# A change to a kernel

A Trainium2 kernel in raw Bass. Each change is traced through the code before it is run; then its result is given, and at the end why.

## The inputs

From the reference program:

~~~python
D_MODEL = 1024
BATCH = 1
SEQ = 256
DEPTH = 2
HEAD_DIM = 64
N_SB_HEADS = 12
SB_WIDTH = N_SB_HEADS * HEAD_DIM
N_MEM_HEADS = 4
MEM_WIDTH = N_MEM_HEADS * HEAD_DIM
MEM_TOKENS = 256
MIX_WIDTH = SB_WIDTH + MEM_WIDTH
POOL_WINDOWS = (2, 4, 8, 16)
N_POOL_GROUPS = len(POOL_WINDOWS)
POOL_WIDTH = SB_WIDTH
POOL_GROUP = POOL_WIDTH // N_POOL_GROUPS
D_FF = -(-8 * D_MODEL // (3 * 256)) * 256
SB_BLOCK = 128
N_A_LAYERS = DEPTH // 2
N_B_LAYERS = DEPTH - N_A_LAYERS
EPS = 1e-6
DEPTH_2 = 1
PLE_DIM = 256
RMS_EPS = 1e-6
A_HEAD_DIM = 64
A_HEADS = D_MODEL // 128
A_WIDTH = A_HEADS * A_HEAD_DIM
MOBA_BLOCK = 256
MOBA_TOPK = 3
Q_CHUNK = 16
REL_BUCKETS = 32
REL_MAX_EXACT = REL_BUCKETS // 2
REL_MAX_DIST = 128
B_HEAD_DIM = 64
B_HEADS = D_MODEL // 128
B_WIDTH = B_HEADS * B_HEAD_DIM
DECAY_RANK = 64
ICLR_RANK = 64
GN_EPS = 64e-5
A_COLS = 4 * A_WIDTH
RW_COLS = 4 * B_WIDTH + DECAY_RANK + ICLR_RANK
IN_COLS = A_COLS + RW_COLS + 2 * D_MODEL
_drawn_inputs = setup_inputs
def setup_inputs(seed=0):
    out = dict(first_inputs(seed))
    for name, value in second_inputs(seed + 1).items():
        if name != "x":
            out[name + "_2"] = value
    return out
def setup_inputs(seed=0):
    import zlib
    import numpy as np
    out = dict(_drawn_inputs(seed))
    spreads = {}
    factors = {'mem_norm': 8.0,
     'b_norm_mix': 6.059,
     'k_k_2': 13.474,
     'ln_x_b_2': 4.283,
     'kv_norm': 3.185,
     'b_norm_ffn': 4.811}
    for name, (base, spread) in spreads.items():
        noise = np.random.default_rng([zlib.crc32(name.encode()), seed]).standard_normal(out[name].shape)
        drawn = base * np.exp(spread * noise) if base else spread * noise
        out[name] = __import__('jax').numpy.asarray(drawn.astype(out[name].dtype))
    for name, factor in factors.items():
        out[name] = (out[name] * factor).astype(out[name].dtype)
    return out
~~~

## The kernel

This version passes the check below. Parts that the changes do not touch are left out, as marked.

~~~python
from contextlib import ExitStack
import numpy as np
import concourse.bass as bass
from concourse import mybir
from concourse.alu_op_type import AluOpType as ALU
ACT = mybir.ActivationFunctionType
F32 = mybir.dt.float32
F32R = mybir.dt.float32r
AX_X = mybir.AxisListType.X
P = 128
D = 1024
T = 256
KD = D // P
# ... lines 14 to 16 left out
FF = 2816
KF = FF // P
# ... lines 19 to 29 left out
U_GUA = 12
N_GU = KF
U_DNA = U_GUA + N_GU
# ... lines 33 to 55 left out
UNIT = 16 * P
DN_TILES = KF // 2
SLOTS = 4
# ... lines 59 to 74 left out
MASKS = ["strict_lower", "strict_upper", "upper", "pair_lower", "pair_upper",
# ... lines 76 to 98 left out
def program(nc, io, out):
    ctx = ExitStack()
    with ctx:
        def sem(name):
            return ctx.enter_context(nc.semaphore(name))
        def sb(name, shape, dt=F32, scope=None):
            return (scope or ctx).enter_context(nc.sbuf_tensor(name, shape, dt))
        hi = sb("hi", [P, SLOTS, UNIT], F32R)
        arrival = ExitStack()
        raw = sb("raw", [P, SLOTS, UNIT], F32, arrival)
        arrival.close()
        lo = sb("lo", [P, SLOTS, UNIT], F32R)
        X = sb("X", [P, KD, T])
# ... lines 112 to 121 left out
        ident = sb("ident", [P, P])
        ones = sb("ones", [P, P])
        rows_ = ExitStack()
        PR = sb("PR", [P, 2, 2, T], F32, rows_)
        PTS = sb("PTS", [P, 2, 2, T], F32, rows_)
        rows_.close()
        YBH = sb("YBH", [P, 4, T], F32R)
        YBL = sb("YBL", [P, 4, T], F32R)
        MX = sb("MX", [P, 2, 2])
        NM = sb("NM", [P, 2, 2])
# ... lines 132 to 139 stand in the diff
        nones = sb("nones", [P, P], F32, block1)
        ntri = sb("ntri", [P, P], F32, block1)
        before = sb("before", [P, 2 * P], F32, block1)
        notbefore = sb("notbefore", [P, 3 * P], F32, block1)
        GU = sb("GU", [P, 2, 2, T], F32, block1)
        SG = sb("SG", [P, 2, T], F32, block1)
        layer_a = ExitStack()
        MEM = sb("MEM", [P, KD, T], F32, layer_a)
        PADW = T + 16
        squares_ = ExitStack()
        SQ8 = sb("SQ8", [P, KD, T], F32, squares_)
        squares_.close()
# ... lines 152 to 156 left out
        layer_a.close()
# ... lines 158 to 161 left out
        layer_b = ExitStack()
# ... lines 163 to 168 left out
        layer_b.close()
        block1.close()
# ... lines 171 to 183 left out
        early = ExitStack()
# ... lines 185 to 188 left out
        early.close()
# ... lines 190 to 193 left out
        prep = ExitStack()
# ... lines 195 to 198 left out
        prep.close()
        mats = ExitStack()
        gram_a = ExitStack()
# ... lines 202 to 205 left out
        gram_a.close()
# ... lines 207 to 212 left out
        solve = ExitStack()
        RHS = sb("RHS", [P, 2, 4, P], F32, solve)
        solve.close()
        ST8 = sb("ST8", [P, 4, 2, HALF], F32, mats)
        GT = sb("GT", [P, 2, 2, HALF], F32, mats)
        MC = ACC[:, :, :].rearrange("p h (q c) -> p h q c", q=4)
        YQ = SQT
        mats.close()
        late = ExitStack()
        SIG = sb("SIG", [P, 2, 2, T], F32, late)
        late.close()
        ps = [ctx.enter_context(nc.psum_tensor(f"ps{i}", [P, 512], F32)) for i in range(6)]
# ... lines 225 to 236 stand in the diff
        eh_ready, el_ready = sem("eh_ready"), sem("el_ready")
        gate_in, silu_done, h_done = sem("gate_in"), sem("silu_done"), sem("h_done")
        sq_done, stat_done, rv_done, rs_done = sem("sq_done"), sem("stat_done"), sem("rv_done"), sem("rs_done")
        const_done = sem("const_done")
        plain_done = sem("plain_done")
        pool_chain, dve_chain, act_chain = sem("pool_chain"), sem("dve_chain"), sem("act_chain")
        att_logits, att_max, att_exp, att_norm = sem("att_logits"), sem("att_max"), sem("att_exp"), sem("att_norm")
        att_turned, att_copied, att_pv, att_out = sem("att_turned"), sem("att_copied"), sem("att_pv"), sem("att_out")
        pads_done, inv_done, pooled_done = sem("pads_done"), sem("inv_done"), sem("pooled_done")
# ... lines 246 to 290 left out
        def width(u):
            return DN_TILES * P if U_DNA <= u < U_DNA + N_DN or U_DNB <= u < U_DNB + N_DN else UNIT
        HEADS = {"mem_a": 0, "mem_b": 4, "own": 8}
        plan = [("consts",), ("mem_in",), ("split", 1), ("mem_sum",), ("split", 2), ("unit_mk", 0), ("x_in",), ("unit_mv", 1),
                ("split", 3), ("x_square",), ("table",), ("x_sum",), ("pads",), ("unit_mk", U_MEMB), ("split", 4),
                ("unit_qm", U_IN), ("split", 5), ("hi", 6)]
        plan += [("unit_pool", U_IN + 1), ("logits", 0), ("logits", 1), ("lo", 6, 0), ("soft", 0), ("soft", 1), ("lo", 6, 1),
                 ("norm", 0), ("norm", 1), ("hi", 7), ("pool", 0)]
        plan += [("unit_pool", U_IN + 2), ("turn", 0), ("logits", 2), ("lo", 7, 0), ("soft", 2), ("lo", 7, 1), ("norm", 2),
                 ("hi", 8), ("pool", 1)]
        plan += [("unit_pool", U_IN + 3), ("pv", 0), ("turn", 1), ("logits", 3), ("lo", 8, 0), ("soft", 3), ("lo", 8, 1),
                 ("norm", 3), ("hi", 9), ("pool", 2)]
        plan += [("unit_mv", U_MVB), ("pv", 1), ("turn", 2), ("lo", 9, 0), ("grouped", 0), ("lo", 9, 1), ("grouped", 1), ("pv", 2),
                 ("turn", 3), ("grouped", 2), ("pv", 3)]
# ... lines 305 to 355 left out
        first, then = recurrence(0), recurrence(1)
        for n, step in ((4, "gn"), (6, "gn2"), (8, "gn3"), (10, "gn4")):
            then[n].append((step, 0))
        own = {n: [] for n in range(len(first) * 2)}
# ... lines 360 to 366 left out
        slots = first + then
# ... lines 368 to 416 left out
        def _(sp):
# ... lines 418 to 439 left out
            sp.dma_start(X[:, :, :], io["x"]).then_inc(x_in, 16)
# ... lines 441 to 443 left out
            for u0, n, off in ((4, U_DNA - 4, 0), (U_DNA, N_DN, U_DNA), (U_K, U_DNB - U_K, N_DN),
# ... lines 445 to 448 left out
                w = DN_TILES * P if n == N_DN else UNIT
# ... lines 450 to 454 left out
            for t0, t1 in ((0, 2), (2, 4), (4, 6), (6, 7), (7, 8)):
                sp.wait_ge(out_ready, t1)
                sp.dma_start(out[:, t0:t1, :], X[:, t0:t1, :]).then_inc(stored, 16)
            sp.wait_ge(stored, 80)
        @block.tensor
        def _(pe):
            def half_ready(u, half):
                pe.wait_ge(hi_ready, u * 2 + 1 + half)
                pe.wait_ge(lo_ready, u * 2 + 1 + half)
            def bank_free(g):
                if not isinstance(g, int) or g >= 2:
                    pe.wait_ge(evac_done, g - 1)
            def product(dst, wh, wl, xh, xl, first, last):
# ... lines 468 to 473 stand in the diff
                in_pieces = isinstance(u, int) and u == U_MEMA
                for m in range(2):
                    if in_pieces:
                        pe.wait_ge(piece_hi, m + 1)
                        pe.wait_ge(piece_lo, m + 1)
                    else:
                        half_ready(u, m)
                    for k in range(KD):
                        if in_pieces and k == KD // 2:
# ... lines 483 to 486 left out
                        last = product(PROJ[gp][:, m * T:(m + 1) * T], hi[:, slot, c], lo[:, slot, c],
                                       rh[:, k0 + k, :], rl[:, k0 + k, :], m == 0 and k == 0, k == KD - 1)
                last.then_inc(unit_done, 1)
            def tokens(u, s, g, gp, rh, rl, k0=0, between=None):
# ... lines 491 to 493 left out
                for i in range(2):
                    if between is not None and i == 1:
                        between()
                    for k in range(KD):
# ... lines 498 to 500 left out
                        wh, wl = (w[:, slot, k * T:(k + 1) * T] for w in (hi, lo))
                        dst = PROJ[gp][:, i * T:(i + 1) * T]
                        nc.tensor.matmul(dst, xh, wh, start=(i == 0 and k == 0), stop=False, skip_group_check=True)
                        nc.tensor.matmul(dst, xh, wl, start=False, stop=False, skip_group_check=True)
                        last = nc.tensor.matmul(dst, xl, wh, start=False, stop=(k == KD - 1), skip_group_check=True)
# ... lines 506 to 516 left out
            def stats_both():
                pe.wait_ge(sq_done, 32)
                pe.wait_ge(rv_done, 5)
                nc.tensor.matmul(STAT[:, 0:T], ones[:, :], ACC[:, 1, :], start=True, stop=True, skip_group_check=True)
                for i in range(2):
                    last = nc.tensor.matmul(STAT[:, T + i:T + i + 1], ACC[:, 1, i * P:(i + 1) * P], ones[:, 0:1],
                                            start=False, stop=True, skip_group_check=True)
                last.then_inc(stat_done, 1)
            def stats(n, cols):
                if n == 6:
                    pe.wait_ge(plain_done, 1)
                    pe.wait_ge(rv_done, 6)
                    nc.tensor.matmul(STAT[:, 0:T], ones[:, :], ACC[:, 0, :], start=True, stop=True,
                                     skip_group_check=True).then_inc(stat_done, 1)
                    return
                need(pe, rv_done, n)
                if n < 2:
                    pe.wait_ge(sums_done, n + 1)
                    last = nc.tensor.matmul(STAT[:, 0:T], ones[:, :], ACC[:, n, :], start=True, stop=True,
                                            skip_group_check=True)
                    if n == 0:
                        for i in range(2):
                            last = nc.tensor.matmul(STAT[:, T + i:T + i + 1], ACC[:, 0, i * P:(i + 1) * P], ones[:, 0:1],
                                                    start=False, stop=True, skip_group_check=True)
# ... lines 541 to 543 left out
                nc.tensor.matmul(STAT[:, 0:T], ones[:, :], ACC[:, 0, :], start=True, stop=False, skip_group_check=True)
                last = nc.tensor.matmul(STAT[:, 0:T], ones[:, :], ACC[:, 1, :], start=False, stop=True, skip_group_check=True)
                if n == 7:
                    pe.wait_ge(y_sq, 4)
                    for m in (6, 7):
                        last = nc.tensor.matmul(STAT[:, 0:T], ones[:, :], SGT[:, m, :], start=False, stop=(m == 7),
                                                skip_group_check=True)
                if cols:
                    for i in range(2):
                        for b in range(2):
                            last = nc.tensor.matmul(STAT[:, T + i:T + i + 1], ACC[:, b, i * P:(i + 1) * P], ones[:, 0:1],
                                                    start=False, stop=(b == 1), skip_group_check=True)
# ... lines 556 to 564 left out
            def unit_mv(u):
                g = first_group(u)
                tokens(u, u % 4, g, g % 2, HH, HL, 8, (lambda: stats(0, True)) if u == 1 else None)
            def unit_qm(u):
# ... lines 569 to 571 left out
                else:
                    simple(HH, HL, 8, lambda u: from_e(8))(u)
            def unit_out(u):
# ... lines 575 to 579 left out
                simple(HH, HL, 0, lambda u: mixed if u == U_OUTA else None)(u)
            def half(u, n):
# ... lines 582 to 584 left out
                dst = PROJ[g % 2][:, n * T:(n + 1) * T]
                if u in V_UNITS:
                    for k in range(KD):
# ... lines 588 to 590 left out
                        wh, wl = (w[:, u % 4, k * T:(k + 1) * T] for w in (hi, lo))
                        nc.tensor.matmul(dst, xh, wh, start=(n == 0 and k == 0), stop=False, skip_group_check=True)
                        nc.tensor.matmul(dst, xh, wl, start=False, stop=False, skip_group_check=True)
                        last = nc.tensor.matmul(dst, xl, wh, start=False, stop=(k == KD - 1), skip_group_check=True)
                else:
                    half_ready(u, n)
                    for k in range(KD):
                        c = slice((n * KD + k) * P, (n * KD + k + 1) * P)
                        last = product(dst, hi[:, u % 4, c], lo[:, u % 4, c], HH[:, 8 + k, :], HL[:, 8 + k, :],
# ... lines 600 to 602 left out
            def out_part(j, m, n0, n1):
# ... lines 604 to 609 left out
                for n in range(n0, n1):
# ... lines 611 to 614 left out
                    last = product(PROJ[g % 2][:, m * T:(m + 1) * T], hi[:, u % 4, c], lo[:, u % 4, c],
                                   HH[:, t, :], HL[:, t, :], m == 0 and n == 0, n == 7)
                if m == 1 and n1 == 8:
                    last.then_inc(unit_done, 1)
            def gu(u0):
                layer = 0 if u0 == U_GUA else 1
                g0 = first_group(u0)
                channels(u0, u0 % 4, g0, g0 % 2, XH, XL, 0, from_x(8 + 16 * layer))
                stats(2 + 2 * layer, False)
                over_units(pe, u0 + 1, N_GU - 1, lambda u, s: channels(
                    u, s, u + (g0 - u0), (g0 + (s - u0)) % 2, XH, XL))
            def down(u0):
                layer = 0 if u0 == U_DNA else 1
                g0 = first_group(u0)
                def half(u, s):
                    h = (s - u0) % 2
                    turn = ((s - u0) % 4) // 2
                    if h == 0:
                        g = (u - u0) // 2 + g0 if isinstance(u, int) else None
                        if g is not None:
                            bank_free(g)
                        else:
                            pe.wait_ge(evac_done, half_i[0] * 2 + (g0 + turn - 1))
                    if h == 1:
                        pe.wait_ge(hl_ready, N_GU * (layer + 1))
                    for k in range(DN_TILES):
                        if k == 0:
                            half_ready(u, 0)
                        if k == 6:
# ... lines 644 to 651 stand in the diff
                with pe.Fori(0, N_DN // 4) as i:
                    half_i[0] = i
                    for j in range(4):
                        half(i * 4 + (u0 + j), (u0 + j) % 4)
            def first_k(u):
                return from_x(16) if u == U_K else None
            def operands(g):
                layer, h = divmod(g, 4)
                q = HALF * (h % 2)
                return (QM[q:q + HALF, h // 2, :], MK[q:q + HALF, layer, h // 2, :],
                        lambda sj: MV[:, layer, sj, h * HALF:(h + 1) * HALF], q)
            def logits(g):
# ... lines 664 to 669 left out
                for i in range(2):
                    for n in (g, g + 1):
                        Q, K, _, _ = operands(n)
                        last = nc.tensor.matmul(LOG[n % 2][:, i * T:(i + 1) * T], Q[:, i * P:(i + 1) * P], K,
                                                start=(i == 0), stop=True, skip_group_check=True)
                last.then_inc(att_logits, 2)
            def turn(g):
# ... lines 677 to 683 left out
            def values_of(g, bank):
                for sj in range(2):
                    for n in (g, g + 1):
                        _, _, values, q = operands(n)
                        last = nc.tensor.matmul(bank[q:q + HALF, 0:T], values(sj), PTS[:, n % 2, sj, :],
                                                start=(sj == 0), stop=(sj == 1), skip_group_check=True)
                last.then_inc(att_pv, 2)
            def pv(g):
                if g % 2:
                    pe.wait_ge(att_copied, g + 1)
                    need(pe, att_out, g // 2 - 1)
                    values_of(g - 1, OUTP[(g // 2) % 2])
            def grouped(b):
# ... lines 697 to 700 left out
                def pieces(bank, col, *parts):
                    for n in range(2):
                        for p0, p1, g, d0, d1 in parts:
                            last = nc.tensor.matmul(bank[p0:p1, col:col + T], WG[:, 2 * g + n, d0:d1],
                                                    src[g][:, 3 * g // 2 + n, 16:16 + T], start=(n == 0 and col == 0),
                                                    stop=(n == 1), skip_group_check=True)
# ... lines 707 to 711 left out
                bank = (LOG[0], LOG[1], OUTP[0])[b]
                for half in range(2):
# ... lines 714 to 716 left out
                    if t % 3 == 0:
                        last = pieces(bank, col, (0, P, g, 0, P))
                    elif t % 3 == 1:
                        last = pieces(bank, col, (0, HALF, g, P, 192), (HALF, P, g + 1, 0, HALF))
                    else:
                        last = pieces(bank, col, (0, P, g, HALF, 192))
                last.then_inc(grouped_done, 1)
            def blogits(g):
# ... lines 725 to 730 left out
                for i in range(2):
                    for n in both:
                        Q, K, _, _ = operands(n)
                        last = nc.tensor.matmul(memory_bank(n)[:, i * T:(i + 1) * T], Q[:, i * P:(i + 1) * P], K,
                                                start=(i == 0), stop=True, skip_group_check=True)
# ... lines 736 to 743 left out
            def out_bank(pair):
# ... lines 745 to 748 left out
                return OUTP[n % 2]
# ... lines 750 to 753 left out
            def sbz(h):
# ... lines 755 to 760 left out
                for own in (True, False):
                    for n in (h, h + 1):
                        q = HALF * (n % 2)
                        Q, K = QT[q:q + HALF, n // 2, :], KT[q:q + HALF, n // 2, :]
                        if own:
                            nc.tensor.matmul(z_bank(n)[:, 0:P], K[:, P:T], Q[:, P:T], start=True, stop=False,
                                             skip_group_check=True)
                        else:
                            last = nc.tensor.matmul(z_bank(n)[:, P:3 * P], K[:, 0:P], Q, start=False, stop=False,
                                                    skip_group_check=True)
                last.then_inc(sb_z, 2)
            def sbcum(h):
                pe.wait_ge(sb_sp, h + 1)
                z, s = z_bank(h), SP[:, h % 2, :]
                nc.tensor.matmul(z[:, 0:3 * P], ntri[:, :], s[:, :], start=False, stop=False, skip_group_check=True)
                nc.tensor.matmul(z[:, 2 * P:3 * P], nones[:, :], s[:, 0:P], start=False, stop=True,
                                 skip_group_check=True).then_inc(sb_cum, 1)
            def sbpv(pair):
                pe.wait_ge(sb_wt, 2 * pair + 2)
                pe.wait_ge(evac_done, first_group(V_UNITS[pair // 2]) + 1)
                bank = out_bank(f"s{pair}")
                for sj in range(2):
                    for h in (2 * pair, 2 * pair + 1):
                        q = HALF * (h % 2)
                        W, c = WT[:, h % 2, :], slice(h * HALF, (h + 1) * HALF)
                        if sj == 0:
                            nc.tensor.matmul(bank[q:q + HALF, 0:T], V[:, 0, c], W[:, P:3 * P], start=True, stop=False,
                                             skip_group_check=True)
                        else:
                            last = nc.tensor.matmul(bank[q:q + HALF, P:T], V[:, 1, c], W[:, 0:P], start=False, stop=True,
                                                    skip_group_check=True)
                last.then_inc(sb_pv, 2)
            def keep_busy(n):
                for _ in range(n):
                    nc.tensor.matmul(STAT[:, 0:P], ones[:, :], ones[:, :], start=True, stop=True, skip_group_check=True)
# ... lines 796 to 798 left out
            def table_():
                pe.wait_ge(buckets_in, 32)
                last = nc.tensor.matmul(LOG[0][0:8, 0:T], RB, OH, start=True, stop=True, skip_group_check=True)
# ... lines 802 to 808 left out
            def mm(dst, w, x, first=False, last=True):
                return nc.tensor.matmul(dst, w, x, start=first, stop=last, skip_group_check=True)
            def unit_rw(u):
                simple(XH, XL, 0, lambda u: from_x(32) if u == U_RW else None)(u)
            def fill(u, half, part=None):
                g = first_group(u)
                ks = range(KD) if part is None else range(part * KD // 2, (part + 1) * KD // 2)
                first = not part
                gate = U_GATE <= u < U_PA or U_QA <= u < U_VA or U_ZA <= u < U_GATE
                if gate:
                    if first:
# ... lines 820 to 822 left out
                    for k in ks:
                        c = slice((half * KD + k) * P, (half * KD + k + 1) * P)
                        last = product(PROJ[g % 2][:, half * T:(half + 1) * T], hi[:, u % 4, c], lo[:, u % 4, c],
                                       XH[:, k, :], XL[:, k, :], half == 0 and k == 0, k == KD - 1)
                elif U_VA <= u < U_ZA:
                    if first:
# ... lines 829 to 831 left out
                    for k in ks:
                        xh, xl = (r[:, k, half * P:(half + 1) * P] for r in (XH, XL))
                        wh, wl = (w[:, u % 4, k * T:(k + 1) * T] for w in (hi, lo))
                        dst = PROJ[g % 2][:, half * T:(half + 1) * T]
                        mm(dst, xh, wh, half == 0 and k == 0, False)
                        mm(dst, xh, wl, False, False)
                        last = mm(dst, xl, wh, False, k == KD - 1)
# ... lines 839 to 1221 left out
        def _(act):
            def split_hi(u, s, n):
# ... lines 1224 to 1230 left out
                nc.scalar.activation(hi[:, s, 0:h], raw[:, s, 0:h], ACT.Copy).then_inc(hi_ready, 1)
                if isinstance(u, int) and u == 1:
                    act.wait_ge(loaded[s], 16)
                nc.scalar.activation(hi[:, s, h:n], raw[:, s, h:n], ACT.Copy).then_inc(hi_ready, 1)
# ... lines 1235 to 1265 left out
            def mem_in_():
                nc.scalar.preload_act_table_set("sqrt_and_others")
                w = UNIT // 4
                def upper(n, into):
                    c = slice(n * w, (n + 1) * w)
                    nc.scalar.activation(hi[:, 0, c], raw[:, 0, c], ACT.Copy).then_inc(into, 1)
# ... lines 1272 to 1290 left out
            def x_square():
                act.wait_ge(sums_done, 1)
                nc.scalar.activation(SQ8[:, :, :], X[:, :, :], ACT.Square).then_inc(squared, 1)
# ... lines 1294 to 1310 left out
            def unit_out(u):
                layer = 0 if u < U_GUA else 1
# ... lines 1313 to 1316 left out
                for m in (2 * j, 2 * j + 1):
                    act.wait_ge(x_done, 16 * layer + m + 1)
                    split_tile(XH[:, m, :], X[:, m, :], vec[:, gain + m:gain + m + 1], xh_ready)
            def gu(u0):
                layer = 0 if u0 == U_GUA else 1
# ... lines 1322 to 1340 left out
            def down(u0):
                layer = 0 if u0 == U_DNA else 1
                def half(u, s, n, m):
                    if n:
                        split_hi(u + AHEAD, (s + AHEAD) % 4, n)
                    if (s - u0) % 2 == 1:
                        act.wait_ge(x_done, m + (8 + 16 * layer + 1))
# ... lines 1348 to 1381 left out
            def turn(g):
# ... lines 1383 to 1386 left out
            def pv(g):
                if g % 2:
                    act.wait_ge(att_pv, g + 1)
                    t = SBT + (g % 4) // 2
                    nc.scalar.activation(HH[:, t, :], OUTP[(g // 2) % 2][:, 0:T], ACT.Copy).then_inc(mh_ready, 1)
            def grouped(b):
                act.wait_ge(grouped_done, b + 1)
                bank = (LOG[0], LOG[1], OUTP[0])[b]
# ... lines 1395 to 1422 left out
            def bpv(g):
                if g % 2:
                    act.wait_ge(att_pv, g + 1)
                    n = PAIRS.index(f"m{(g - 4) // 2}")
                    nc.scalar.activation(HH[:, tile_of(n), :], OUTP[n % 2][:, 0:T], ACT.Copy).then_inc(mh_ready, 1)
# ... lines 1428 to 1440 left out
            def sbpv(pair):
                act.wait_ge(sb_pv, 2 * pair + 2)
                n = PAIRS.index(f"s{pair}")
                nc.scalar.activation(HH[:, tile_of(n), :], OUTP[n % 2][:, 0:T], ACT.Copy).then_inc(mh_ready, 1)
# ... lines 1445 to 1651 left out
            def unit_egate(u):
# ... lines 1653 to 1657 left out
                if j < 3:
                    act.wait_ge(unit_done, u + 1)
                    bank = PROJ[g % 2][:, :].rearrange("p (a b) -> p a b", a=2)
                    nc.scalar.activation(SIG[:, j % 2, :, :], bank, ACT.Sigmoid).then_inc(sig_done, 2)
# ... lines 1662 to 1685 left out
        def _(dve):
# ... lines 1687 to 1691 left out
            def split_lo(u, s, n):
                h = n // 2 if n == UNIT else 6 * P
                for half, (a, b) in enumerate(((0, h), (h, n))):
                    dve.wait_ge(hi_ready, u * 2 + 1 + half)
                    nc.vector.tensor_tensor(lo[:, s, a:b], raw[:, s, a:b], hi[:, s, a:b].bitcast(F32),
# ... lines 1697 to 1700 left out
            def bank_of(u):
                g = first_group(u)
                return PROJ[g % 2][:, :]
            def lower(dst, src, gain, upper):
                if gain is None:
                    return nc.vector.tensor_tensor(dst, src, upper.bitcast(F32), ALU.subtract)
                return nc.vector.scalar_tensor_tensor(dst, src, gain, upper.bitcast(F32), ALU.mult, ALU.subtract)
            def rstd(n, cols, eps=EPS):
# ... lines 1709 to 1711 left out
                link(nc.vector.tensor_scalar(RV[:, 0:w], STAT[:, 0:w], 1.0 / D, eps, ALU.mult, ALU.add))
# ... lines 1713 to 1724 left out
            def mem_in_():
                w = UNIT // 4
                def lower_weight(n, after, count, into):
                    c = slice(n * w, (n + 1) * w)
                    dve.wait_ge(after, count)
                    nc.vector.tensor_tensor(lo[:, 0, c], raw[:, 0, c], hi[:, 0, c].bitcast(F32), ALU.subtract).then_inc(into, 1)
                def tiles(k0, k1):
                    for k in range(k0, k1):
                        dve.wait_ge(eh_ready, k + 1)
                        c = VEC["mem_norm"] + k
                        lower(HL[:, 8 + k, :], MEM[:, k, :], vec[:, c:c + 1], HH[:, 8 + k, :]).then_inc(el_ready, 1)
# ... lines 1736 to 1741 left out
            def sum_of(n):
# ... lines 1743 to 1745 left out
                link(nc.vector.tensor_tensor(SQ8[:, 0:4, :], SQ8[:, 0:4, :], SQ8[:, 4:8, :], ALU.add))
                link(nc.vector.tensor_tensor(SQ8[:, 0:2, :], SQ8[:, 0:2, :], SQ8[:, 2:4, :], ALU.add))
                nc.vector.tensor_tensor(ACC[:, n, :], SQ8[:, 0, :], SQ8[:, 1, :], ALU.add).then_inc(sums_done, 1)
            def x_in_():
                for k in range(KD):
                    dve.wait_ge(xh_ready, k + 1)
                    c = VEC["a_norm_mix"] + k
                    lower(XL[:, k, :], X[:, k, :], vec[:, c:c + 1], XH[:, k, :]).then_inc(xl_ready, 1)
            def pads():
# ... lines 1755 to 1764 left out
                nc.vector.tensor_scalar(fnsq[:, :], fnsq[:, :], EPS, None, ALU.add)
# ... lines 1766 to 1791 left out
            def pool(j):
# ... lines 1793 to 1795 left out
                def add(dst, src, by, t0, t1):
                    link(nc.vector.tensor_tensor(dst[:, t0:t1, w], src[:, t0:t1, w], src[:, t0:t1, shifted(by)], ALU.add))
# ... lines 1798 to 1800 left out
                add(SA, UP, 1, t0, t1)
                add(SB, SA, 2, max(t0, 1), t1)
                if j > 0:
                    add(SA, SB, 4, max(t0, 3), t1)
                if j > 1:
                    add(SB, SA, 8, t0, t1)
# ... lines 1807 to 1815 left out
            def grouped(b):
                bank = (LOG[0], LOG[1], OUTP[0])[b]
                for t in (2 * b, 2 * b + 1):
                    dve.wait_ge(mh_ready, 2 * b + 3)
                    c = VEC["a_scale"] + t
                    lower(HL[:, t, :], bank[:, (t % 2) * T:(t % 2 + 1) * T], vec[:, c:c + 1], HH[:, t, :]).then_inc(ml_ready, 1)
                dve.wait_ge(ml_ready, 2 * b + 3)
                dve.sem_inc(grouped_free, 1)
            def unit_out(u):
                layer = 0 if u < U_GUA else 1
                j = u - (U_OUTA, U_OUTB)[layer]
                if layer == 0 and j == 0:
# ... lines 1828 to 1831 left out
                nc.vector.tensor_tensor(X[:, 2 * j, :], X[:, 2 * j, :], src[:, 0, :], ALU.add).then_inc(x_done, 1)
                nc.vector.tensor_tensor(X[:, 2 * j + 1, :], X[:, 2 * j + 1, :], src[:, 1, :], ALU.add).then_inc(x_done, 1)
                dve.wait_ge(x_done, 16 * layer + 2 * j + 2)
                dve.sem_inc(evac_done, 1)
                if j > 0:
                    xlower(layer, 2 * j - 2 if j < 3 else 6)
                if layer == 0 or j > 1:
                    ahead(u)
                if j == 2:
                    xlower(layer, 4)
            def xlower(layer, m0):
                gain = VEC[("a_norm_ffn", "b_norm_ffn")[layer]]
                for m in (m0, m0 + 1):
                    dve.wait_ge(xh_ready, 8 + 16 * layer + m + 1)
                    lower(XL[:, m, :], X[:, m, :], vec[:, gain + m:gain + m + 1], XH[:, m, :]).then_inc(xl_ready, 1)
            def gu(u0):
                layer = 0 if u0 == U_GUA else 1
                m0 = N_GU * layer
                g0 = first_group(u0)
                if layer == 0:
                    dve.wait_ge(table_stored, 16)
                def hidden_in(u, s):
                    dve.wait_ge(unit_done, u + 1)
                    src = PROJ[(g0 + (s - u0)) % 2][:, :].rearrange("p (a b) -> p a b", a=2)
# ... lines 1856 to 1859 left out
                def hidden_out(u, s):
# ... lines 1861 to 1865 left out
                    if isinstance(m, int):
                        d, a, c = HL[:, m, :], GU[:, b, 1, :], HH[:, m, :]
                    else:
                        d, a, c = HL[:, bass.ds(m, 1), :], GU[:, b, 1:2, :], HH[:, bass.ds(m, 1), :]
# ... lines 1870 to 1875 left out
                rstd(2 + 2 * layer, False)
                dve.wait_ge(rs_done, 3 + 2 * layer)
# ... lines 1878 to 1882 left out
            def down(u0):
                layer = 0 if u0 == U_DNA else 1
                g0 = first_group(u0)
                c = VEC["kv_norm"]
                gains = vec[:, c:c + KD] if layer == 0 else gfp[:, :]
                def tile(a, m):
                    if isinstance(m, int):
                        return a[:, m:m + 1] if a is gains else a[:, m:m + 1, :]
                    return a[:, bass.ds(m, 1)] if a is gains else a[:, bass.ds(m, 1), :]
                def half(u, s, n, m):
                    odd = (s - u0) % 2 == 1
                    turn = ((s - u0) % 4) // 2
# ... lines 1895 to 1902 stand in the diff
                    if n and not late:
                        split_lo(u + AHEAD, (s + AHEAD) % 4, n)
                    if odd:
                        dve.wait_ge(xh_ready, m + (16 + 16 * layer + 1))
                        nc.vector.scalar_tensor_tensor(tile(XL, m), tile(X, m), tile(gains, m), tile(XH, m).bitcast(F32),
                                                       ALU.mult, ALU.subtract).then_inc(xl_ready, 1)
                    if n and late:
                        split_lo(u + AHEAD, (s + AHEAD) % 4, n)
                with dve.Fori(0, N_DN // 4 - 1) as i:
                    for j in range(4):
                        half(i * 4 + (u0 + j), (u0 + j) % 4, DN_TILES * P, i * 2 + j // 2)
# ... lines 1914 to 1927 left out
            def esplit(part):
                c = VEC["b_norm_mix"]
                for k in range(4 * part, 4 * part + 4):
                    dve.wait_ge(eh_ready, 8 + k + 1)
                    lower(HL[:, 8 + k, :], X[:, k, :], vec[:, c + k:c + k + 1], HH[:, 8 + k, :]).then_inc(el_ready, 1)
# ... lines 1933 to 1946 left out
            def pv(g):
                if g % 2:
# ... lines 1949 to 1951 left out
                    lower(HL[:, t, :], OUTP[(g // 2) % 2][:, 0:T], None, HH[:, t, :]).then_inc(ml_ready, 1)
# ... lines 1953 to 1976 left out
            def lower_pair(pair):
# ... lines 1978 to 1980 left out
                lower(HL[:, t, :], OUTP[n % 2][:, 0:T], None, HH[:, t, :]).then_inc(ml_ready, 1)
# ... lines 1982 to 1986 left out
            def sblog(h):
# ... lines 1988 to 1990 left out
                link(nc.vector.scalar_tensor_tensor(S, z_bank(h)[:, 0:3 * P], 0.0, LG[:, h % 2, :], ALU.max, ALU.add))
                nc.vector.tensor_tensor(S[:, 0:2 * P], S[:, 0:2 * P], before[:, :], ALU.mult).then_inc(sb_sp, 1)
            def sbcum(h):
                dve.wait_ge(sb_cum, h + 1)
                nc.vector.tensor_tensor(SP[:, h % 2, :], z_bank(h)[:, 0:3 * P], notbefore[:, :], ALU.add).then_inc(sb_arg, 1)
# ... lines 1996 to 2015 left out
            def rw_first():
                nc.vector.memset(C[:, :, 0:1], 0.0)
                a, b = VEC["mu_shift_2"], VEC["k_a_2"]
                nc.vector.tensor_scalar(rest[:, 0:17], vec[:, a:a + 17], -1.0, 1.0, ALU.mult, ALU.add)
                nc.vector.tensor_scalar(rest[:, 17:21], vec[:, b:b + 4], -1.0, 1.0, ALU.mult, ALU.add).then_inc(rest_done, 1)
# ... lines 2021 to 2039 left out
            def split_half(u, half):
                if u < N_UNITS:
# ... lines 2042 to 2044 left out
                    nc.vector.tensor_tensor(lo[:, u % 4, part], raw[:, u % 4, part], hi[:, u % 4, part].bitcast(F32),
# ... lines 2046 to 2052 left out
            def fill(u, half, part=None):
# ... lines 2054 to 2079 left out
                else:
# ... lines 2081 to 2087 left out
                    nc.vector.tensor_tensor(a, halves(PROJ[(g + half) % 2][:, :]), a, ALU.mult).then_inc(evac_done, 1)
# ... lines 2089 to 2093 left out
            def shift(part):
# ... lines 2095 to 2097 left out
                for t in range(a, b):
                    last = nc.vector.scalar_tensor_tensor(C[:, t, 1:], C[:, t, 1:], rest[:, t:t + 1], SHT[:, t - a, :],
                                                          ALU.mult, ALU.add)
# ... lines 2101 to 2161 left out
            def madd(h):
# ... lines 2163 to 2167 left out
                nc.vector.tensor_tensor(PR[:, e, :, :], halves(ps[b][:, :]), BI[:, e, :, ::-1],
                                        ALU.add).then_inc(taken[b], 1)
# ... lines 2170 to 2201 left out
            def grams(g, wave):
# ... lines 2203 to 2210 left out
                if wave == 0:
# ... lines 2212 to 2218 left out
                    nc.vector.tensor_tensor(flat(MM), flat(MM), mask("eye", 8), ALU.add).then_inc(inverse_done, 1)
# ... lines 2220 to 2229 left out
            def level_n(g, lvl):
# ... lines 2231 to 2233 left out
                nc.vector.tensor_tensor(NN.rearrange("p h q c -> p h (q c)"), NN.rearrange("p h q c -> p h (q c)"), both[:, :, T:2 * T],
                                        ALU.add).then_inc(taken[NA], 1)
# ... lines 2236 to 2257 left out
            def sa(g):
                for hh, b in enumerate((NC, LOG1)):
                    full(b)
                    nc.vector.tensor_tensor(SAO[:, hh, :, :], quarters(ps[b][:, 0:T]), WU[:, hh, :, HALF:P],
                                            ALU.add).then_inc(taken[b], 1)
            def yt(g):
                skip(NB, NA)
            def gn(g):
                y = KK[:, 2 * g:2 * g + 2, :]
                full(GN)
                nc.vector.scalar_tensor_tensor(y, halves(ps[GN][:, :]), -1.0 / HALF, y, ALU.mult, ALU.add).then_inc(taken[GN], 1)
                dve.wait_ge(taken[GN], fills[GN])
                nc.vector.tensor_tensor(YQ[:, :, :], y, y, ALU.mult).then_inc(gn_sq, 1)
            def gn2(g):
                full(GN)
                nc.vector.tensor_scalar(NR[:, 0:8], ps[GN][:, 0:8], 1.0 / HALF, GN_EPS, ALU.mult, ALU.add).then_inc(taken[GN], 1)
# ... lines 2274 to 2292 left out
            def unit_pb(u):
                g = first_group(u)
                for half in range(2):
# ... lines 2296 to 2302 left out
                    nc.vector.tensor_tensor(b, halves(PROJ[(g + half) % 2][:, :]), b, ALU.mult).then_inc(evac_done, 1)
                    dve.wait_ge(evac_done, g + half + 1)
                    nc.vector.tensor_tensor(a, a, b, ALU.add).then_inc(merged, 1)
# ... lines 2306 to 2323 left out
            def post():
                dve.wait_ge(rs_done, 8)
                dve.wait_ge(h_ready, 8)
                def lower_of(m):
                    dve.wait_ge(xh_ready, 48 + m + 1)
                    lower(XL[:, m, :], X[:, m, :], None, XH[:, m, :]).then_inc(xl_ready, 1)
                for m in range(KD):
# ... lines 2331 to 2333 left out
                    nc.vector.tensor_tensor(X[:, m, :], X[:, m, :], SGT[:, 8 + m, :], ALU.add).then_inc(y_done, 1)
# ... lines 2335 to 2340 left out
            def unit_egate(u):
                j = u - U_EGATE
                dve.wait_ge(evac_done, first_group(u))
                for m0, m1 in ((0, 2),) if j < 3 else ((0, 1), (1, 2)):
# ... lines 2345 to 2350 left out
                    nc.vector.tensor_tensor(x, x, s, ALU.add).then_inc(out_ready, m1 - m0)
# ... lines 2352 to 2371 left out
        def _(pool):
# ... lines 2373 to 2405 left out
            def squares(n, m, src):
# ... lines 2407 to 2412 left out
                else:
                    link(nc.gpsimd.tensor_tensor(SQT[:, h, :], src, src, ALU.mult))
                    pool.wait_ge(sq_done, 8 * n + m)
                    nc.gpsimd.tensor_tensor(ACC[:, h, :], ACC[:, h, :], SQT[:, h, :], ALU.add).then_inc(sq_done, 1)
            def residual_both(base):
                for m in range(KD):
                    pool.wait_ge(x_done, base + m + 1)
# ... lines 2420 to 2427 left out
                    else:
                        link(nc.gpsimd.tensor_scalar(qf, q, f, None, ALU.mult))
                        pool.wait_ge(sq_done, 24 + m)
                        nc.gpsimd.tensor_tensor(ACC[:, 1, :], ACC[:, 1, :], qf, ALU.add).then_inc(sq_done, 1)
                        link(nc.gpsimd.tensor_tensor(ACC[:, 0, :], ACC[:, 0, :], q, ALU.add))
                pool.sem_inc(plain_done, 1)
            def residual(n, base):
                def tiles(*_):
                    for m in range(KD):
                        pool.wait_ge(x_done, base + m + 1)
# ... lines 2438 to 2443 left out
            def h_():
# ... lines 2445 to 2447 left out
                for m in range(KD):
                    c = VEC["final_norm"] + m
                    link(nc.gpsimd.tensor_scalar(X[:, m, :], X[:, m, :], vec[:, c:c + 1], None, ALU.mult))
                    nc.gpsimd.tensor_tensor(X[:, m, :], X[:, m, :], RS[:, 0, :], ALU.mult).then_inc(h_ready, 1)
# ... lines 2452 to 2466 left out
            def out2(u):
                if u == U_OUT2 + 3:
                    pool.wait_ge(stat_done, 7)
                    base = 32
                    for m in range(6):
# ... lines 2472 to 2475 left out
                        else:
                            pool.wait_ge(sq_done, base + m)
                            nc.gpsimd.tensor_tensor(a, a, q, ALU.add).then_inc(sq_done, 1)
# ... lines 2479 to 2554 left out
~~~

## The check

Each version is built for the chip and then run in the instruction-level simulator with its race detector on. The run must end, and the outputs must be finite and agree with the reference within bounds. A version can fail by a data race, a semaphore race, a deadlock, NaN or inf, wrong values, a read of memory that it has not written, or a refusal by the build. The simulator fills memory that was never written with NaN and refuses most reads of bytes that still belong to an earlier tile.

## Change 1, to the kernel above

~~~diff
--- before.py
+++ after.py
@@ -132,8 +132,8 @@
         SM = sb("SM", [P, 2, 2])
         RC = sb("RC", [P, 2, 2])
         block1 = ExitStack()
-        HH = sb("HH", [P, KF, T], F32R, block1)
-        HL = sb("HL", [P, KF, T], F32R, block1)
+        H2 = sb("H2", [P, 2, KF, T], F32R, block1)
+        HH, HL = H2[:, 0, :, :], H2[:, 1, :, :]
         MK = sb("MK", [P, 2, 2, T], F32, block1)
         MV = sb("MV", [P, 2, 2, T], F32, block1)
         QM = sb("QM", [P, 2, T], F32, block1)
@@ -225,12 +225,14 @@
         both = ctx.enter_context(nc.psum_tensor("ps67", [P, 2, 512], F32))
         ps += [both[:, 0, :], both[:, 1, :]]
         PROJ, STAT, LOG, TRA, OUTP = ps[0:2], ps[2], ps[3:5], ps[5], ps[6:8]
+        DOWN = OUTP
         loaded = [sem(f"loaded{i}") for i in range(SLOTS)]
         vecs_in, x_in, mem_in, group_in = sem("vecs_in"), sem("x_in"), sem("mem_in"), sem("group_in")
         hi_ready, lo_ready = sem("hi_ready"), sem("lo_ready")
         unit_done = sem("unit_done")
         evac_done = sem("evac_done")
         x_done = sem("x_done")
+        x_part = sem("x_part")
         xh_ready, xl_ready = sem("xh_ready"), sem("xl_ready")
         mh_ready, ml_ready = sem("mh_ready"), sem("ml_ready")
         hh_ready, hl_ready = sem("hh_ready"), sem("hl_ready")
@@ -468,6 +470,9 @@
                 nc.tensor.matmul(dst, wh, xh, start=first, stop=False, skip_group_check=True)
                 nc.tensor.matmul(dst, wh, xl, start=False, stop=False, skip_group_check=True)
                 return nc.tensor.matmul(dst, wl, xh, start=False, stop=last, skip_group_check=True)
+            def wide_product(bank, wh, wl, x, first, last):
+                nc.tensor.matmul(bank[:, 0:T], wl, x[:, 0, :], start=first, stop=False, skip_group_check=True)
+                return nc.tensor.matmul(bank, wh, x, start=False, stop=last, skip_group_check=True)
             def channels(u, s, g, gp, rh, rl, k0=0, ready=None):
                 slot = s
                 bank_free(g)
@@ -644,8 +649,8 @@
                             half_ready(u, 1)
                         c = slice(k * P, (k + 1) * P)
                         t = h * DN_TILES + k
-                        last = product(PROJ[(g0 + turn) % 2][:, 0:T], hi[:, s, c], lo[:, s, c],
-                                       HH[:, t, :], HL[:, t, :], h == 0 and k == 0, h == 1 and k == DN_TILES - 1)
+                        last = wide_product(DOWN[turn], hi[:, s, c], lo[:, s, c], H2[:, :, t, :],
+                                            h == 0 and k == 0, h == 1 and k == DN_TILES - 1)
                     last.then_inc(unit_done, 1)
                 pe.wait_ge(hl_ready, N_GU * layer + DN_TILES)
                 half_i = [None]
@@ -1895,8 +1900,10 @@
                     count = m + (8 + 16 * layer + 1)
                     if odd:
                         dve.wait_ge(unit_done, u + 1)
-                        src = PROJ[(g0 + turn) % 2][:, 0:T].rearrange("p (a b) -> p a b", a=1)
-                        nc.vector.tensor_tensor(tile(X, m), tile(X, m), src, ALU.add).then_inc(x_done, 1)
+                        upper, lower_ = (DOWN[turn][:, n * T:(n + 1) * T].rearrange("p (a b) -> p a b", a=1) for n in range(2))
+                        nc.vector.tensor_tensor(tile(X, m), tile(X, m), upper, ALU.add).then_inc(x_part, 1)
+                        dve.wait_ge(x_part, m + (8 * layer + 1))
+                        nc.vector.tensor_tensor(tile(X, m), tile(X, m), lower_, ALU.add).then_inc(x_done, 1)
                         dve.wait_ge(x_done, count)
                         dve.sem_inc(evac_done, 1)
                     late = isinstance(m, int) and m == KD - 1
~~~

### Trace

1. The diff, hunk by hunk.
- Hunk 1: `HH` and `HL` become views `H2[:, 0, :, :]` and `H2[:, 1, :, :]` of one F32R tensor `[P, 2, KF, T]`, with KF = 2816/128 = 22.
- Hunk 2: `DOWN = OUTP`, which is `ps[6:8]`, the two banks of `both`.
- Hunk 3: new semaphore `x_part`.
- Hunk 4: `wide_product`, two matmuls: `wl` against `x[:, 0, :]` into `bank[:, 0:T]`, then `wh` against all of `x` into the whole bank.
- Hunk 5: PE `down` writes `DOWN[turn]` in place of `PROJ[(g0 + turn) % 2][:, 0:T]`, with operand `H2[:, :, t, :]`.
- Hunk 6: DVE `down` adds two halves of `DOWN[turn]` into `X`, with `x_part` between them.

2. Space and layout. Each old tensor held 22 × 256 × 4 = 22528 bytes per partition; `H2` holds 45056, the same total at the same place in the stack. `HL` starts 22528 bytes in, a multiple of 4. Uses such as `HH[:, m, :]` and `HL[:, bass.ds(m, 1), :]` keep shape `[P, 22, 256]`; dim 0 steps one row of `H2`. How the builder slices a view with a register offset lies outside the printed lines.

3. Operands of the wide matmul. `H2[:, :, t, :]` is `[128, 2, 256]` with steps 5632 and 1 elements. The Trainium skill, "SBUF — State Buffer", states that later dims are element steps inside the partition and that a step of 32768 overflows the 16-bit field; 5632 fits, and the largest offset, 5632 + 21 × 256 + 255 = 11263, is the last element of the row. The output is `both[:, turn, :]`, 512 fp32, exactly one bank, and the moving operand has 512 elements. In PE `half`, `s = (u0 + j) % 4` is a Python int, so `h`, `turn` and `t` are ints: `turn` is 0, 0, 1, 1 for j = 0..3, and `t` runs 0..10 for h = 0 and 11..21 for h = 1. `DOWN[turn]` indexes a list with an int.

4. Do the written-bits let columns 256..511 start clean? At h = 0, k = 0 the first matmul has `start=True` and writes columns 0..255 on 128 partitions. The Trainium skill, "PSUM — Partial Sum Buffer", states that such a matmul clears the bits of the whole 2 KiB bank on the quadrants it writes, and that a later matmul without the flag adds where the bit is set and overwrites where it is clear. The second matmul therefore adds `wh·HH` onto `wl·HH` in columns 0..255 and overwrites columns 256..511 with `wh·HL`. For k = 1 up to h = 1, k = 10 both matmuls add. Stale contents of the upper columns, and attention output in columns 0..255 of `OUTP`, never enter the sum.

5. Arithmetic. The old `product` summed `wh·xh + wh·xl + wl·xh` in one column range. The new columns 0..255 hold `wl·HH + wh·HH`, columns 256..511 hold `wh·HL`, and DVE adds both into `X`. The three terms match; only the fp32 order of addition changes.

6. Does the generator's `n` overwrite the parameter `n` of `half(u, s, n, m)`? The line reads `(... for n in range(2))`, a generator expression with its own scope. The later `if n and not late: split_lo(u + AHEAD, (s + AHEAD) % 4, n)` still sees `DN_TILES * P`. Inside the generator `turn` is a closure over an int and the unpacking consumes it at once.

7. Counts on `x_part`. Only DVE increments it, once per odd half. With `m = i * 2 + j // 2` and the groups m = 0..7 that `late = ... m == KD - 1` implies, layer 0 waits for 1, 2, ..., 8: m = 0 waits for 1 after one increment, m = 4 for 5, m = 7 for 8. Layer 1 waits for m + 9: 9 at m = 0, 16 at m = 7. Each wait follows directly after the increment that reaches it, and the next increment is issued only after the wait, so one increment alone can meet it. The tail calls of `half` (lines 1914 to 1927) are left out; they use the same function and the same `m` that `count` uses.

8. Same-engine hazard on `X`. The first add writes `tile(X, m)`, the second reads and writes it. The Trainium skill, "VectorE: DVE Perf Modes", warns that a read after a write on DVE needs a semaphore. `dve.wait_ge(x_part, m + (8 * layer + 1))` is that wait, with the increment attached to the first add. Each add takes one PSUM input, shaped `[P, 1, 256]` like `tile(X, m)`.

9. Consumers of `x_done`. It still rises once per m, now on the second add, so `count` = 9..16 in layer 0 and 25..32 in layer 1 is unchanged. ACT's `act.wait_ge(x_done, m + (8 + 16 * layer + 1))` and Pool's `pool.wait_ge(x_done, base + m + 1)` pass only after both halves are in `X`.

10. Reuse of `DOWN[turn]` inside the loop. DVE reads after `dve.wait_ge(unit_done, u + 1)`, incremented by the last matmul of the odd unit; matmuls complete in program order, so the earlier ones are done. DVE then waits on `x_done`, the second add, which follows the first, before `sem_inc(evac_done, 1)`. PE at trip i waits `evac_done >= 2i + g0 + turn - 1`: group g = g0 + 2i + turn needs group g − 2 evacuated. At i = 1, turn = 0 that is group g0, the previous user of `DOWN[0]`; at i = 3, turn = 1 it is group g0 + 5, i.e. i = 2, turn = 1, the previous user of `DOWN[1]`. While DVE reads bank 6, PE writes bank 7.

11. Can attention readers of `OUTP` overlap the first down write? ACT copies `OUTP` in `pv`, `grouped`, `bpv`, `sbpv`; DVE reads it in `lower(...)`, incrementing `ml_ready`. Those reads produce `HH`/`HL` tiles consumed by the out projection, whose result feeds `X`, then `gu`, then `hl_ready`. PE's `pe.wait_ge(hl_ready, N_GU * layer + DN_TILES)` precedes the loop, and `hl_ready` comes from DVE after those reads. ACT's copy is tied to DVE by `mh_ready`, as in `dve.wait_ge(mh_ready, 2 * b + 3)`. The chain orders them.

12. Can a later writer of banks 6 and 7 overtake DVE's last reads (groups m = 6, 7)? The units that follow call `bank_free(g)`: group g0 + 8 waits for `evac_done >= g0 + 7` (m = 6 done), group g0 + 9 for g0 + 8 (m = 7 done). They also wait through `from_x(16)` or `from_x(32)` on `XH`/`XL`, written after `x_done` for each tile. Printed writers of `OUTP` after layer 0 need K, Q and V projections first. The bodies of `from_x`, `memory_bank`, `z_bank` and the order of the plan after `down` are left out.

13. Weighing. Flags, sums, shapes and counts close on printed lines, and no fault follows from them. The riskiest new access is the PE write into `DOWN[turn]` against DVE's two reads of the previous group, closed by `pe.wait_ge(evac_done, half_i[0] * 2 + (g0 + turn - 1))`. Residual risk lies in an unseen writer of banks 6 or 7 straight after `down`, and in the builder's handling of a 3-D float32r moving operand. The forecast is a pass.

Verdict before the run: it passes the check (chance of passing: 80 in 100).

### Result

The version passed the check. It also gave the right result on a Trainium2 chip.

## Why change 1 passed

A near version read memory that it had not written, or went out of bounds:

~~~text
RuntimeError: Attempt to read data for sbuf tensor H2 (id: 30) accessed memory that's potentially conflicting with
  - HH (line 105, 
~~~

From that version to this one:

~~~diff
--- before.py
+++ after.py
@@ -133,9 +133,6 @@
         RC = sb("RC", [P, 2, 2])
         block1 = ExitStack()
-        overlay = ExitStack()
-        H2 = sb("H2", [P, 2, KF, T], F32R, overlay)
-        overlay.close()
-        HH = sb("HH", [P, KF, T], F32R, block1)
-        HL = sb("HL", [P, KF, T], F32R, block1)
+        H2 = sb("H2", [P, 2, KF, T], F32R, block1)
+        HH, HL = H2[:, 0, :, :], H2[:, 1, :, :]
         MK = sb("MK", [P, 2, 2, T], F32, block1)
         MV = sb("MV", [P, 2, 2, T], F32, block1)
~~~

The easiest place to break was the name under which the wide matmul reads the hidden tiles. `wide_product` needs upper and lower parts as one operand, `H2[:, :, t, :]`, 512 elements for one bank. The line that keeps it right is `HH, HL = H2[:, 0, :, :], H2[:, 1, :, :]`: writes to `HH` and `HL` are writes to `H2`, so every byte read under that name was written under it.

The near version allocated `H2` in `overlay`, closed that scope, then allocated `HH` and `HL` as separate tensors in the released space, 2 × 22528 = 45056 bytes. Nothing then wrote `H2`. The message names the pair: a read of "sbuf tensor H2 (id: 30)" conflicting with `HH`. The rule comes from the check and the message: the simulator refuses most reads of bytes that belong to another tensor. The message names no instruction; the read is likely the first matmul of `wide_product`. The passing kernel holds the same `wide_product` lines, protected by the views. That overlay on a chip: not run.

The remaining risks are closed by `start=first`, which per the Trainium skill, "PSUM — Partial Sum Buffer", clears the bits of the whole bank, by `dve.wait_ge(x_part, m + (8 * layer + 1))`, and by the `evac_done` wait before `DOWN[turn]` is rewritten.

The trace in hindsight. Steps 4, 8 and 10 decided it, closing the written-bits, the DVE hazard on `X` and the reuse of `DOWN[turn]`. Step 2 checked size and layout of the views but did not state that they make `H2` the written name, the point the near version exposes. Steps 7 (tail calls), 11 (the chain from `ml_ready` to `hl_ready`) and 12 (later writers of banks 6 and 7) rested on left-out lines. The pass with the race detector on settles 11 and 12 for the simulated run; the build and the chip result settle the register-offset slice of a view and the 3-D float32r operand.

To carry over. When two SBUF tensors are merged so that one instruction can read both, check that the old names become views of the new tensor, so that its bytes are written under the name that is read. A separate tensor may be laid over the same addresses through a closed scope, as `raw` and `lo` are in this kernel, but the simulator refuses most reads through one name of bytes that were last written through the other.
